# A change to a kernel

A Trainium2 kernel in Tile. Each change is traced through the code before it is run; then its result is given, and at the end why.

## The inputs

From the reference program:

~~~python
D_MODEL = 1024
BATCH = 1
SEQ = 1024
DEPTH = 1
DEC_BATCH = 1
DEC_SEQ = 256
PAST_LEN = 128
N_FGROUPS = 4
FGROUP_DIM = 64
F_WIDTH = N_FGROUPS * FGROUP_DIM
N_HEADS = 6
QK_NOPE_DIM = 128
QK_ROPE_DIM = 64
V_HEAD_DIM = 128
QK_HEAD_DIM = QK_NOPE_DIM + QK_ROPE_DIM
Q_LORA_RANK = 384
KV_LORA_RANK = 256
ATTN_WIDTH = N_HEADS * V_HEAD_DIM
MIX_WIDTH = F_WIDTH + ATTN_WIDTH
IN_WIDTH = F_WIDTH + Q_LORA_RANK + KV_LORA_RANK + QK_ROPE_DIM
D_FF = ((8 * D_MODEL // 3 + 255) // 256) * 256
ROPE_THETA = 10000.0
EPS = 1e-6
Q_BLOCK = 128
SM_SCALE = 1.0 / math.sqrt(QK_HEAD_DIM)
kernel_name = "fnet_mla_parallel_encoder"
_drawn_inputs = setup_inputs
def setup_inputs(seed: int = 0) -> dict:
    key = jax.random.key(seed)
    ks = jax.random.split(key, 16)
    f32 = jnp.float32
    def w(k, shape, fan_in):
        return jax.random.normal(k, shape, f32) * (fan_in ** -0.5)
    def gain(k, shape):
        return 1.0 + 0.02 * jax.random.normal(k, shape, f32)
    return {
        "x_prompt": jax.random.normal(ks[0], (BATCH, SEQ, D_MODEL), f32),
        "x_sample": jax.random.normal(ks[1], (DEC_BATCH, DEC_SEQ, D_MODEL), f32),
        "norm_mix_g": gain(ks[2], (DEPTH, D_MODEL)),
        "w_in": w(ks[3], (DEPTH, D_MODEL, IN_WIDTH), D_MODEL),
        "q_norm_g": gain(ks[4], (DEPTH, Q_LORA_RANK)),
        "w_q_up": w(ks[5], (DEPTH, Q_LORA_RANK, N_HEADS * QK_HEAD_DIM), Q_LORA_RANK),
        "kv_norm_g": gain(ks[6], (DEPTH, KV_LORA_RANK)),
        "w_kv_up": w(ks[7], (DEPTH, KV_LORA_RANK, N_HEADS * (QK_NOPE_DIM + V_HEAD_DIM)), KV_LORA_RANK),
        "w_out": w(ks[8], (DEPTH, MIX_WIDTH, D_MODEL), MIX_WIDTH),
        "norm_ffn_g": gain(ks[9], (DEPTH, D_MODEL)),
        "w_gate": w(ks[10], (DEPTH, D_MODEL, D_FF), D_MODEL),
        "w_up": w(ks[11], (DEPTH, D_MODEL, D_FF), D_MODEL),
        "w_down": w(ks[12], (DEPTH, D_FF, D_MODEL), D_FF),
        "final_norm_g": gain(ks[13], (D_MODEL,)),
    }
def setup_inputs(seed=0):
    import zlib
    import numpy as np
    out = dict(_drawn_inputs(seed))
    spreads = {}
    factors = {'norm_mix_g': 6.766,
     'q_norm_g': 8.0,
     'kv_norm_g': 8.0,
     'norm_ffn_g': 4.049,
     'final_norm_g': 2.742}
    for name, (base, spread) in spreads.items():
        noise = np.random.default_rng([zlib.crc32(name.encode()), seed]).standard_normal(out[name].shape)
        drawn = base * np.exp(spread * noise) if base else spread * noise
        out[name] = __import__('jax').numpy.asarray(drawn.astype(out[name].dtype))
    for name, factor in factors.items():
        out[name] = (out[name] * factor).astype(out[name].dtype)
    return out
~~~

## The kernel

This version passes the check below. Parts that the changes do not touch are left out, as marked.

~~~python
import math
from contextlib import ExitStack
import concourse.bass as bass
import concourse.tile as tile
from concourse import mybir
from concourse._compat import with_exitstack
from concourse.masks import make_identity
F32 = mybir.dt.float32
F32R = mybir.dt.float32r
AF = mybir.ActivationFunctionType
ALU = mybir.AluOpType
AX = mybir.AxisListType
P = 128
D = 1024
T = 1280
S0, S1 = 1024, 256
TC = [(0, 512), (512, 512), (1024, 256)]
KD = D // P
FW, QR, KVR, RD, VD = 256, 384, 256, 64, 128
H = 6
KQ, KKV = QR // P, KVR // P
DFF = 2816
NF = DFF // P
EPS = 1e-6
SM = 1.0 / math.sqrt(192.0)
def f(ap):
    return ap.bitcast(F32)
@with_exitstack
def encoder_kernel(ctx, tc, A, out):
# ... lines 30 to 40 left out
    sb = ctx.enter_context(tc.tile_pool(name="sb", bufs=1))
    ps = ctx.enter_context(tc.tile_pool(name="ps", bufs=1, space=bass.MemoryType.PSUM))
    dr = ctx.enter_context(tc.tile_pool(name="dr", bufs=1, space=bass.MemoryType.DRAM))
    n_w, n_s = 9, 60
    uid, flip = [0], [0]
    def nm(s):
        uid[0] += 1
        return f"{s}_{uid[0]}"
    def wtile(shape, dt, s="w"):
        return sb.tile(shape, dt, tag="w", bufs=n_w, name=nm(s))
    def vtile(shape, dt, s="v"):
        return sb.tile(shape, dt, tag="s", bufs=n_s, name=nm(s))
    def pair(n, s):
        if n <= 256:
            t = vtile([P, 2, n], F32R, s)
            return (t[:, 0, :], t[:, 1, :])
        return (vtile([P, n], F32R, s), vtile([P, n], F32R, s))
    def sl(hl, a, b):
        return (hl[0][:, a:b], hl[1][:, a:b])
    def tmp(shape, dt=F32, s="tmp"):
        return sb.tile(shape, dt, tag="tmp", bufs=5, name=nm(s))
    def wraw(n):
        return sb.tile([P, n], F32, tag="wraw", bufs=4, name=nm("wraw"))
    def araw(shape):
        return vtile(shape, F32, "araw")
    def bank(n=512, s="mm"):
        return ps.tile([P, n], F32, tag="mm", bufs=4, name=nm(s))
    def big(s="sc"):
        flip[0] ^= 1
        return ps.tile([P, 1024], F32, tag=f"sc{flip[0]}", bufs=1, name=nm(s))
    def act_copy(o, i, scale=None):
        if scale is None:
            nc.scalar.activation(o, i, AF.Copy)
        else:
            nc.scalar.activation(o, i, AF.Copy, scale=scale)
    def sub_lo(eng, o, i, hi):
        eng.tensor_tensor(o, i, f(hi), op=ALU.subtract)
    def split_ps(hl, src):
        act_copy(hl[0], src)
        sub_lo(nc.vector, hl[1], src, hl[0])
    def mm3(o, L, R, first, last, again=False, whole=False):
        n = o.shape[-1]
        parts = [slice(0, 256), slice(256, 512)] if n == 512 and not whole else [slice(0, n)]
        for i, (a, b) in enumerate(((0, 0), (0, 1), (1, 0))):
            for j, c in enumerate(parts):
                end = last and i == 2 and j == len(parts) - 1
                nc.tensor.matmul(o[:, c], L[a], R[b][:, c], start=first and i == 0 and j == 0, stop=end, skip_group_check=again)
    nc.scalar.preload_act_table_set("natural_log_exp_and_others")
    ident = sb.tile([P, P], F32, name="ident")
    make_identity(nc, ident)
    ones_r = sb.tile([P, P], F32R, name="ones_r")
    nc.vector.memset(f(ones_r), 1.0)
    eps = sb.tile([P, 1], F32, name="eps")
    nc.vector.memset(eps, EPS)
    gains = sb.tile([P, 31], F32, name="gains")
# ... lines 96 to 99 left out
    alt = sb.tile([P, 2], F32R, name="alt")
# ... lines 101 to 103 left out
    r2 = sb.tile([P, 256], F32, name="r2")
    rcol = sb.tile([P, 10], F32, name="rcol")
    krst, krt, krw = {}, {}, {}
    def wload(src, n):
        r = wraw(n)
        nc.sync.dma_start(r, src)
        return r
    def wsplit(r, n):
        t = wtile([P, 2, n], F32R, "whl")
        act_copy(t[:, 0, :], r)
        sub_lo(nc.gpsimd, t[:, 1, :], r, t[:, 0, :])
        return t
    class Weights:
        def __init__(self, specs):
            self.specs, self.raw, self.hl, self.nl, self.ns, self.end = specs, {}, {}, 0, 0, len(specs)
        def load(self, upto):
            while self.nl < min(upto, self.end):
                src, n = self.specs[self.nl]
                self.raw[self.nl] = wload(src, n)
                self.nl += 1
        def split(self, upto, ahead=2):
            while self.ns < min(upto, len(self.specs)):
                self.load(self.ns + 1)
                self.hl[self.ns] = wsplit(self.raw.pop(self.ns), self.specs[self.ns][1])
                self.ns += 1
                self.load(self.ns + ahead)
        def get(self, i):
            assert i in self.hl, i
            return self.hl[i]
    class Rstd:
        def __init__(self, acc, n, dim):
            self.acc, self.n, self.dim, self.out = acc, n, dim, None
        def pre(self):
            self.hl = pair(self.n, "ssq")
            act_copy(self.hl[0], self.acc)
            sub_lo(nc.vector, self.hl[1], self.acc, self.hl[0])
        def sum(self, b):
            n = self.n
            if isinstance(self.acc, list):
                for i, q in enumerate(self.acc):
                    nc.tensor.matmul(b[:, :n], f(ones_r), q, start=i == 0, stop=i == len(self.acc) - 1)
            else:
                nc.tensor.matmul(b[:, :n], ones_r, self.hl[0], start=True, stop=False)
                nc.tensor.matmul(b[:, :n], ones_r, self.hl[1], start=False, stop=True)
        def mid(self, b=None):
            n = self.n
            if b is None:
                b = bank()
                self.sum(b)
            a = vtile([P, n], F32, "ln")
            nc.scalar.activation(a, b[:, :n], AF.Ln, bias=eps, scale=1.0 / self.dim)
            r0 = vtile([P, n], F32, "r0")
            nc.scalar.activation(r0, a, AF.Exp, scale=-0.5)
            self.t = (b, a, r0)
        def post_op(self, i):
            n = self.n
            b, a, r0 = self.t
            if i == 0:
                self.v = vtile([P, n], F32, "var")
                nc.vector.tensor_scalar(self.v, b[:, :n], 1.0 / self.dim, EPS, op0=ALU.mult, op1=ALU.add)
            elif i == 1:
                nc.vector.tensor_tensor(a, r0, r0, op=ALU.mult)
            elif i == 2:
                nc.vector.scalar_tensor_tensor(a, a, -0.5, self.v, op0=ALU.mult, op1=ALU.mult)
            else:
                self.r = vtile([P, n], F32, "rstd") if self.out is None else self.out
                nc.vector.scalar_tensor_tensor(self.r, a, 1.5, r0, op0=ALU.add, op1=ALU.mult)
        def post(self):
            for i in range(4):
                self.post_op(i)
            return self.r
    WA, WB, wa2, wb2, wr = [None] * KD, [None] * KD, [None], [None], {}
    X, xr, xacc = {}, {}, {}
    def load_w(k):
        wr[k] = wraw(960)
        for c0, c1 in ((0, 512), (512, 960)) if k == 0 else ((0, 960),):
            nc.sync.dma_start(wr[k][:, c0:c1], A["w_in"][k * P : (k + 1) * P, c0:c1])
            if c0 == 0 and k < 2:
                load_x(0, k)
    def split_w(k, part):
        if part == 0:
            if k % 2 == 0:
                wa2[0] = wtile([P, 2, 2, 512], F32R, "wA")
            t = WA[k] = wa2[0][:, k % 2]
            r = wr[k][:, 0:512]
        else:
            if k % 2 == 0:
                wb2[0] = wtile([P, 2, 2, 448], F32R, "wB")
            t = WB[k] = wb2[0][:, k % 2]
            r = wr[k][:, 512:960]
# ... lines 194 to 196 left out
    def load_x(t, k):
        t0, n = TC[t]
        xr[t, k] = araw([P, n])
        nc.sync.dma_start(xr[t, k], A["x"][k * P : (k + 1) * P, t0 : t0 + n])
    def split_x(t, k, eng):
# ... lines 202 to 210 left out
        else:
            s = tmp([P, n])
            nc.scalar.activation(s, r, AF.Square)
            nc.gpsimd.tensor_tensor(xacc[t], xacc[t], s, op=ALU.add)
    def wcol(k, c0, c1):
        if c1 <= 512:
            return (WA[k][:, 0, c0:c1], WA[k][:, 1, c0:c1])
        return (WB[k][:, 0, c0 - 512 : c1 - 512], WB[k][:, 1, c0 - 512 : c1 - 512])
    NPJ = KQ + KKV
    rb, aout, raws, cacc, CN, U = {}, {}, {}, {}, {}, {}
    xch, cch = {}, {}
    def phase_A(t, hooks={}):
        n = TC[t][1]
        b0, b1, m4 = big(), big(), bank()
        outs = [b0[:, 0:n], b0[:, 512 : 512 + n], b1[:, 0:n], b1[:, 512 : 512 + n], m4[:, :n]]
        for k in range(KD):
            hooks.get(k, lambda: None)()
            for m in range(NPJ):
                mm3(outs[m], wcol(k, m * P, (m + 1) * P), X[t, k], k == 0, k == KD - 1)
        aout[t] = outs
    def x_pre(t):
        xch[t] = Rstd(xacc.pop(t), TC[t][1], D)
        xch[t].pre()
    def x_mid(t):
        xch[t].mid()
    def x_post(t):
        rb[t] = xch[t].post()
    def evac_A(t):
        n = TC[t][1]
        accs = [None, None]
        for m in range(NPJ):
# ... lines 242 to 244 left out
            i = 0 if m < KQ else 1
            s = tmp([P, n]) if accs[i] is not None else vtile([P, n], F32, "cacc")
            nc.scalar.activation(s, c, AF.Square)
            if accs[i] is None:
                accs[i] = s
            else:
                nc.gpsimd.tensor_tensor(accs[i], accs[i], s, op=ALU.add)
        cch[t] = [Rstd(accs[0], n, QR), Rstd(accs[1], n, KVR)]
    def c_pre(t):
        for ch in cch[t]:
            ch.pre()
    def c_mid(t):
        for ch in cch[t]:
            ch.mid()
    def c_post(t):
        for ch in cch[t]:
            ch.post()
    def c_norm(t, m):
        i, j, g = (0, m, g_q) if m < KQ else (1, m - KQ, g_kv)
        c = raws.pop((t, m))
        nc.vector.scalar_tensor_tensor(c, c, g[:, j : j + 1], cch[t][i].r, op0=ALU.mult, op1=ALU.mult)
        o = pair(TC[t][1], "cn")
        act_copy(o[0], c)
        sub_lo(nc.gpsimd, o[1], c, o[0])
        CN[t, m] = o
    ub, UQ, FU, EU, eu2 = {}, {}, {}, {}, [None]
    def proj_U(t, j):
        b = bank()
        for k in range(KD):
            w = WB[k]
            L = sl(X[t, k], j * P, (j + 1) * P)
            mm3(b[:, :320], L, (w[:, 0, 128:448], w[:, 1, 128:448]), k == 0, k == KD - 1)
        ub[t, j] = b
# ... lines 278 to 294 left out
    def rope_k(t):
# ... lines 296 to 298 left out
        kr = krw.pop(t)
        ca, sa = tmp([P, nj, 2, 32]), tmp([P, nj, 2, 32])
        for o, c in ((ca, 0), (sa, 1)):
            cs = rope_cs[:, i : i + nj, c : c + 1, :].broadcast_to([P, nj, 2, 32])
# ... lines 303 to 311 left out
    def fold_U(q, eng):
# ... lines 313 to 325 left out
        if q % 2:
            eu2[0] = wtile([P, 2, 2, 512], F32R, "E")
        t = eu2[0][:, (q - 1) % 2]
        o = EU[q - 1] = (t[:, 0, :], t[:, 1, :])
        eng.tensor_copy(o[0], e)
        sub_lo(eng, o[1], e, o[0])
    def rcols(t):
        t0, n = TC[t]
        b = bank()
        nj = n // P
        for j in range(nj):
            nc.tensor.transpose(b[:, 32 * j : 32 * j + 32], rb[t][0:32, j * P : (j + 1) * P], ident[0:32, 0:32])
        nc.vector.tensor_copy(
            rcol[:, t0 // P : t0 // P + nj], b[:, 0 : 32 * nj].rearrange("p (j c) -> p j c", c=32)[:, :, 0]
        )
# ... lines 341 to 343 left out
    iq = len(wspec)
    wspec += [(A["wq"][:, 768 * i : min(768 * (i + 1), 3456)], min(768, 3456 - 768 * i)) for i in range(5)]
    ib = len(wspec)
    wspec += [(A["basis"][n * P : (n + 1) * P, :], 1024) for n in range(2)] + [(A["basis_s"], 512)]
    ikv += [len(wspec), len(wspec) + 1]
    wspec += wkv[1:]
    io = len(wspec)
    wspec += [(A["w_out"][m * P : (m + 1) * P, :], 1024) for m in range(8)] * 2
    idn = len(wspec)
    wspec += [(A["w_down"][ff * P : (ff + 1) * P, :], 1024) for ff in range(NF)]
    W = Weights(wspec)
    W.end = idn
    def kr_transpose(t):
        t0, n = TC[t]
        b = bank()
        for j in range(n // P):
            src = krt[t][:, j].rearrange("p a c -> p (a c)")
            nc.tensor.transpose(b[:, j * P : (j + 1) * P], src, ident)
        krst[t] = vtile([P, n], F32R, "krst")
        act_copy(krst[t][0:64, :], b[0:64, :n])
        h = tmp([P, n], F32R)
        act_copy(h[64:128, :], b[64:128, :n])
        nc.vector.tensor_tensor(krst[t][64:128, :], b[64:128, :n], f(h[64:128, :]), op=ALU.subtract)
    def late_consts():
        nc.sync.dma_start(rope_cs.rearrange("p a b c -> p (a b c)"), A["rope"])
        d = tmp([P, 256])
        nc.sync.dma_start(d, A["dft"])
        act_copy(dft[0], d)
        sub_lo(nc.gpsimd, dft[1], d, dft[0])
# ... lines 373 to 456 left out
    x_post(1)
    W.split(2)
    proj_U(1, 1)
    rcols(1)
    evac_A(1)
    W.split(4)
    evac_U(1, 0)
    evac_U(1, 1)
# ... lines 465 to 471 left out
    for h in range(H):
        for t, (t0, n) in enumerate(TC):
            qd[h, t, 0] = dr.tile([P, n], F32, name=f"qn{h}_{t}")
            if h % 2 == 0:
                qd[h // 2, t, 1] = dr.tile([P, n], F32, name=f"qr{h}_{t}")
    def wq_piece(p, c):
        t = W.get(iq + p // 2)
        o = (p % 2) * 384
        return (t[:, 0, o + c[0] : o + c[1]], t[:, 1, o + c[0] : o + c[1]])
# ... lines 481 to 493 left out
    def q_nope(t, h):
        t0, n = TC[t]
        b = bank()
        for k in range(KQ):
            mm3(b[:, :n], wq_piece(3 + h, (k * P, (k + 1) * P)), CN[t, k], k == 0, k == KQ - 1)
        s = tmp([P, n])
        act_copy(s, b[:, :n])
        nc.scalar.dma_start(qd[h, t, 0], s)
    mixd = {}
    for c in range(8):
        for t, (t0, n) in enumerate(TC):
            mixd[c, t] = dr.tile([P, n], F32, name=f"mix{c}_{t}")
    def store_mix(c, t, s):
        nc.gpsimd.dma_start(mixd[c, t], s)
    def channel_dft(c, half, lo_hl, hi_hl, tl):
# ... lines 509 to 517 left out
        mm3(s[:, 0:2], Dc, sl(hi_hl, 0, 2), True, True)
        bs = tmp([P, half])
        act_copy(bs, b[:, :half])
        y = [tmp([P, half]) for _ in range(2)]
        act_copy(y[0][:, 0:1], a[:, 0:1])
        act_copy(y[1][:, 0:1], s[:, 0:1])
        def put(i, o, k0, k1, step):
            ks = slice(k0, k1, step)
            n = abs(k1 - k0)
            op = ALU.add if i else ALU.subtract
            nc.vector.tensor_tensor(y[i][:, o : o + n], a[:, ks], bs[:, ks], op=op)
# ... lines 529 to 540 left out
    rd = {(h, t): dr.tile([1, TC[t][1]], F32, name=f"rs{h}_{t}") for h in range(H) for t in range(3)}
    Kn, Vt, Q, qraw, late = {}, {}, {}, {}, []
    def flush(part=None):
        for i in (0, 1):
            if part in (None, i):
                for fns in late:
                    fns[i]()
        if part != 0:
            late.clear()
    def kproj(h, t, now=True):
        t0, n = TC[t]
        w = W.get(ikv[h // 2])
        b = bank()
        for kk in range(KKV):
            o = (h % 2) * 256 + kk * P
            mm3(b[:, :n], (w[:, 0, o : o + P], w[:, 1, o : o + P]), CN[t, KQ + kk], kk == 0, kk == KKV - 1)
        k = Kn[h, t] = pair(n, "kn")
        late.append((lambda: act_copy(k[0], b[:, :n]), lambda: sub_lo(nc.vector, k[1], b[:, :n], k[0])))
        if now:
            flush()
    def vproj(hp, t, j, now=True):
        t0, n = TC[t]
        w = W.get(ikv[hp])
        b = bank()
        for kk in range(KKV):
            L = sl(CN[t, KQ + kk], j * P, (j + 1) * P)
# ... lines 567 to 579 left out
    def qload(h, t):
        t0, n = TC[t]
        rn, rr = araw([P, n]), araw([P, n])
        nc.sync.dma_start(rn, qd[h, t, 0])
        for g in range(4):
            o = 64 * (g % 2) + 32 * (h % 2)
            nc.sync.dma_start(rr[32 * g : 32 * g + 32, :], qd[h // 2, t, 1][o : o + 32, :])
        qraw[h, t] = (rn, rr)
    def qsplit(h, t, i):
        r = qraw[h, t][i]
        q = pair(TC[t][1], "q")
        act_copy(q[0], r)
        sub_lo(nc.gpsimd, q[1], r, q[0])
        Q.setdefault((h, t), []).append(q)
    MX, mxraw = {}, {}
    KEPT = {(H - 2, 0), (H - 1, 0), (H - 1, 1), (H - 1, 2)}
    MOVED = {(h, t) for h in range(H - 1) for t in (0, 1)}
    LAG = 6
    QL, QS, READY0 = 3, 1, 4
    def mload(c, t):
        t0, n = TC[t]
        mxraw[c, t] = araw([P, n])
        nc.sync.dma_start(mxraw[c, t], mixd[c, t])
    def msplit(c, t, eng):
        r = mxraw.pop((c, t))
        o = pair(TC[t][1], "mx")
        act_copy(o[0], r)
        sub_lo(eng, o[1], r, o[0])
        MX[c, t] = o
    class Block:
        def __init__(self, h, t):
            self.h, self.t = h, t
            self.n = TC[t][1]
            self.nq = self.n // P
            self.keys = (0, 1) if t < 2 else (2,)
            self.nk = sum(TC[kt][1] for kt in self.keys) // P
            self.P, self.done = {}, 0
            self.acc, self.sc, self.nb = None, {}, {}
            self.moved = (h, t) in MOVED
            self.parts, self.Y, self.ready = [], [], None
# ... lines 620 to 636 left out
        def maximum(self, i):
            b, w = self.sc[i]
            mx = sb.tile([P, 1], F32, tag="mx", bufs=6, name=nm("mx"))
            nc.vector.tensor_reduce(mx, b[:, :w], axis=AX.X, op=ALU.max)
            nb = sb.tile([P, 1], F32, tag="nb", bufs=6, name=nm("nb"))
            nc.vector.tensor_scalar(nb, mx, -SM, None, op0=ALU.mult)
            self.nb[i] = nb
        def exp(self, i):
            b, w = self.sc.pop(i)
            if i == 0:
                self.sums = sb.tile([P, 4, 2], F32, tag="sm", bufs=4, name=nm("sm"))
            sm = self.sums[:, i, :]
            self.done += 1
            if not self.moved:
                if i % 2 == 0:
                    make = wtile if w > 256 else vtile
                    self.parts.append(make([P, 2, w], F32, "P"))
                self.P[i] = self.parts[i // 2][:, i % 2]
                nc.scalar.activation(self.P[i], b[:, :w], AF.Exp, bias=self.nb[i], scale=SM, accum_out=sm[:, 0:1])
                return
            if i == 0:
                self.parts = [wtile([P, 2, 8, 4, 32], F32, "P") for _ in range(2)]
            src = b.rearrange("p (k c j) -> p k c j", c=4, j=32)
            for a in range(2):
# ... lines 661 to 664 left out
        def inverse(self):
            r = sb.tile([P, 4], F32, tag="rs", bufs=4, name=nm("rs"))
            q = self.nq
            if self.moved:
                nc.vector.tensor_tensor(r[:, :q], self.sums[:, :q, 0], self.sums[:, :q, 1], op=ALU.add)
                nc.vector.reciprocal(r[:, :q], r[:, :q])
            else:
                nc.vector.reciprocal(r[:, :q], self.sums[:, :q, 0])
            nc.sync.dma_start(rd[self.h, self.t].rearrange("o (q p) -> p (o q)", p=P), r[:, :q])
        def spread(self):
            self.r = vtile([P, self.n], F32, "r")
            nc.sync.dma_start(self.r, rd[self.h, self.t].broadcast_to([P, self.n]))
        def move(self, a):
            if a % 2 == 0:
                self.Y.append(wtile([P, 2, 8, 4, 32], F32, "Y"))
            for c in range(4):
                nc.sync.dma_start(
                    self.Y[a // 2][32 * c : 32 * c + 32, a % 2], self.parts[c // 2][32 * a : 32 * a + 32, c % 2]
                )
        def squares(self, kp):
            o = wraw(1024)
            for a in range(2):
                src = self.Y[a][:, :, 2 * kp : 2 * kp + 2].rearrange("p a k q i -> p (k q) a i")
                dst = o.rearrange("p (k a i) -> p k a i", a=4, i=32)[:, :, 2 * a : 2 * a + 2, :]
                nc.vector.transpose(dst, src)
            return o[:, 0:512], o[:, 512:1024]
        def trans(self, kc):
            b = bank()
            for j in range(self.nq):
                nc.tensor.transpose(b[:, j * P : (j + 1) * P], self.P[j][:, kc * P : (kc + 1) * P], ident)
            return b[:, : self.n]
        def pv(self, kc, pt):
# ... lines 697 to 701 left out
            if kc == self.nk - 1:
                s = tmp([P, self.n])
                nc.vector.tensor_tensor(s, self.acc[:, : self.n], self.r, op=ALU.mult)
                if (self.h, self.t) in KEPT:
# ... lines 706 to 711 left out
    S = [(n, i) for n, b in enumerate(blocks) for i in range(b.nq)]
    V = [(b, kp) for b in blocks for kp in range(b.nk // 2)]
# ... lines 714 to 717 left out
    def at(s, fn):
        extra.setdefault(s, []).append(fn)
    for n, b in enumerate(blocks):
        if n + 1 < len(blocks):
            nx = blocks[n + 1]
            at(max(first[n] - QL, 0), lambda nx=nx: qload(nx.h, nx.t))
            for i in range(2):
                at(first[n + 1] - 2 - QS + i, lambda nx=nx, i=i: qsplit(nx.h, nx.t, i))
        if b.t == 1 and b.h % 2 == 0 and b.h + 2 < H:
            at(first[n], lambda h=b.h: W.load(ikv[h // 2 + 1] + 1))
            at(first[n] + 6, lambda h=b.h: W.split(ikv[h // 2 + 1] + 1, 0))
        if b.t == 1:
            h = b.h + 1
# ... lines 731 to 736 left out
            else:
                for c in range(6):
                    at(first[n] + 1 + c // 2, lambda c=c: mload(c, 0))
                    at(first[n] + 3 + c // 2, lambda c=c: msplit(c, 0, nc.vector))
                at(first[n] + 4, lambda: W.split(io + 2))
    pend, prev, turned, moves, count = [], None, [], [], 0
    stores, fresh, short = [], [], []
    def store():
        for s in stores:
            nc.sync.dma_start(*s)
        stores[:] = fresh
        fresh.clear()
    def shift(k):
        for _ in range(min(k, len(moves))):
            b, a = moves.pop(0)
            b.move(a)
    def step(cur, more=()):
# ... lines 754 to 757 left out
        heads, short[:] = short[:], []
        while V and room > 0:
            b, kp = V[0]
            if kp == 0 and b.t < 2 and b.done == b.nq and b not in heads and (not b.moved or count >= b.ready):
                heads.append(b)
            if b.moved and b.ready is not None and count >= b.ready:
                pop = V.pop(0)
                room -= 1
            elif not b.moved and b.done == b.nq and len(new) < 3:
                V.pop(0)
                new += [(b, kc, b.trans(kc)) for kc in (2 * kp, 2 * kp + 1)]
                room -= b.nq / 4
                if b.nq == 4 and len(new) > 2: room = 0
            else:
                break
# ... lines 773 to 781 left out
        for pt, (b, kc, src) in zip(pts, new):
            sub_lo(nc.gpsimd if b.moved and kc % 2 else nc.vector, pt[1], src, pt[0])
        if pop is not None:
            b, kp = pop
# ... lines 786 to 810 left out
        if cur is not None:
            shift(2 if full else 1)
    rope = wtile([P, 2, 1024], F32, "rope")
    rope_c, rope_s = rope[:, 0], rope[:, 1]
    nc.sync.dma_start(rope_c, A["rope_c"])
# ... lines 816 to 821 left out
    q_rope(1, 0)
    cch[1][0].post()
    q_nope(0, 1)
    q_rope(1, 2)
# ... lines 826 to 829 left out
    c_norm(1, 2)
    cch[1][1].post()
    kproj(0, 0)
    q_nope(0, 2)
# ... lines 834 to 839 left out
    c_norm(1, 4)
    q_rope(1, 1)
    qsplit(0, 0, 0)
    qsplit(0, 0, 1)
    W.split(5)
    fold_U(0, nc.vector)
    q_nope(1, 1)
    q_rope(2, 1)
    fold_U(1, nc.vector)
    W.split(6)
    kr_transpose(1)
    q_nope(1, 2)
    kproj(0, 1)
    q_nope(2, 2)
    fold_U(2, nc.vector)
    fold_U(3, nc.vector)
    W.split(ib + 1)
    more = [(t, h) for h in range(3, H) for t in (0, 2, 1)]
    vp = [(t, j) for t in range(3) for j in range(TC[t][1] // P)]
    for s in range(4):
        step(S[s], extra.get(s, ()))
        if s == 3:
            W.split(ib + 2)
            step(None)
        for a in more[9 * s // 4 : 9 * (s + 1) // 4]:
            q_nope(*a)
        vproj(0, *vp[s])
        if s == 0:
            fold_U(4, nc.vector)
    W.split(ib + 3, 0)
    R, Rh = [], {}
    for c in range(2):
        r = big()
        for j in range(2):
            w = W.get(ib + j)
            for q in range(4):
                qs = slice(q * 256, (q + 1) * 256)
                L = sl(EU[q], j * 256 + c * P, j * 256 + (c + 1) * P)
                mm3(r[:, qs], L, (w[:, 0, qs], w[:, 1, qs]), j == 0 and q % 2 == 0, False)
        w = W.get(ib)
        o0, o1 = sl(EU[2], c * P, (c + 1) * P)
        mm3(r[:, 0:256], (o0[0:1], o1[0:1]), (w[0:1, 0, 768:1024], w[0:1, 1, 768:1024]), False, True)
        o = r[:, 512:514]
        for j in range(2):
            for e in sl(EU[0], j * 256 + c * P, j * 256 + (c + 1) * P):
                nc.tensor.matmul(o, e, alt, start=False, stop=False)
        nc.tensor.matmul(o, o0[0:1], alt[0:1], start=False, stop=False)
        nc.tensor.matmul(o, o1[0:1], alt[0:1], start=False, stop=True)
        for hf in range(2):
            Rh[c, hf] = pair(512, "R")
            src = r[:, hf * 512 : (hf + 1) * 512].rearrange("p (a k) -> p a k", a=2)
            split_ps([x.rearrange("p (k a) -> p a k", a=2) for x in Rh[c, hf]], src)
        if c == 0:
            for a in vp[4:7]:
                vproj(0, *a)
    shift(4)
    ws = W.get(ib + 2)
    Rs = [bank(), bank()]
    for c in range(2):
        for n in range(2):
            L = sl(U[n], c * P, (c + 1) * P)
            mm3(Rs[c][:, :256], L, (ws[:, 0, n * 256 : (n + 1) * 256], ws[:, 1, n * 256 : (n + 1) * 256]), n == 0, n == 1)
        Rh[c, 2] = pair(256, "Rs")
        split_ps(Rh[c, 2], Rs[c][:, :256])
    channel_dft(0, 512, Rh[0, 0], Rh[0, 1], (0, 1))
    for a in vp[7:10]:
        vproj(0, *a)
    channel_dft(1, 512, Rh[1, 0], Rh[1, 1], (0, 1))
    for c in range(2):
        r = Rh[c, 2]
        at(5 + c, lambda c=c, r=r: channel_dft(c, 128, sl(r, 0, 128), sl(r, 128, 256), (2,)))
    blocks[0].ready = count + READY0
    for s in range(4, len(S)):
        step(S[s], extra.get(s, ()))
    while (7, 0) not in MX:
        step(None)
    store()
    store()
    Ha, Hb, HV, hacc, HN = {}, {}, {}, {}, {}
    hd = [dr.tile([P, 1024], F32, name=f"hd{m}") for m in range(8)]
    hd2 = dr.tile([P, 8, 256], F32, name="hd2")
    def hview(m, t):
        if (m, t) in HV:
            return HV[m, t]
        if t < 2:
            return Ha[m // 2][:, m % 2, t * 512 : (t + 1) * 512]
        return Hb[0][:, m, :]
    def square_sum(acc, m, t):
        n = TC[t][1]
        if m == 0:
            acc[t] = vtile([P, n], F32, "hacc")
            nc.scalar.activation(acc[t], hview(m, t), AF.Square)
        else:
            q = tmp([P, n])
            nc.scalar.activation(q, hview(m, t), AF.Square)
            nc.gpsimd.tensor_tensor(acc[t], acc[t], q, op=ALU.add)
    xres = {}
    def load_res(m, t):
        t0, n = TC[t]
        xres[m, t] = araw([P, n])
        nc.sync.dma_start(xres[m, t], A["x"][m * P : (m + 1) * P, t0 : t0 + n])
    def out_proj(w, m, t):
        n = TC[t][1]
        b = bank()
        for c in range(8):
            mm3(b[:, :n], (w[:, 0, c * P : (c + 1) * P], w[:, 1, c * P : (c + 1) * P]), MX[c, t], c == 0, c == 7)
        if t == 0 and m % 2 == 0:
            Ha[m // 2] = wtile([P, 2, 1024], F32, "h")
        elif t == 2 and m == 0:
            Hb[0] = wtile([P, 8, 256], F32, "hb")
        nc.vector.tensor_tensor(hview(m, t), b[:, :n], xres.pop((m, t)), op=ALU.add)
        square_sum(hacc, m, t)
        if t == 1:
            nc.sync.dma_start(hd[m], Ha[m // 2][:, m % 2, :])
        elif t == 2 and m == 7:
            nc.sync.dma_start(hd2, Hb[0])
    hch = {}
    def scaled(o, m, t):
        g = g_ffn[:, m : m + 1]
        nc.vector.scalar_tensor_tensor(o, hview(m, t), g, hch[t].r, op0=ALU.mult, op1=ALU.mult)
    def split(o, c, eng):
        act_copy(o[0], c)
        sub_lo(eng, o[1], c, o[0])
        return o
    B = {k: [None] * 4 for k in ("B11", "B21", "B22", "T1", "T2", "T3", "T4")}
    C0 = {}
    def low(c):
        return (None, c)
    def split_block(k, eng):
        for j, (h, c) in enumerate(B[k]):
            B[k][j] = split((vtile([P, 512], F32R, "b") if h is None else h, vtile([P, 512], F32R, "b")), c, eng)
    def chunk0(m):
        C0[m] = vtile([P, 512], F32, "c")
        scaled(C0[m], m, 0)
    def parts0(m):
        B["B21" if m > 3 else "B11"][m % 4] = split(pair(512, "b"), C0[m], nc.gpsimd if m > 3 else nc.vector)
    def plain2(m):
        g = g_ffn[:, m : m + 1]
        o = HN[m, 2] = pair(256, "hn")
        act_copy(o[0], hview(m, 2), scale=g)
        nc.vector.scalar_tensor_tensor(o[1], hview(m, 2), g, f(o[0]), op0=ALU.mult, op1=ALU.subtract)
    load_res(0, 0)
    for m in range(8):
        W.split(io + m + 2)
        load_res(m + 1, 0) if m < 7 else load_res(0, 1)
        out_proj(W.get(io + m), m, 0)
        step(None)
        mload(m, 1) if m < 7 else None
        mload(m, 2) if m < 7 else None
        if m:
            msplit(m - 1, 1, nc.vector)
            msplit(m - 1, 2, nc.vector)
    assert not V and not pend
    hch[0] = Rstd(hacc[0], 512, D)
    hch[0].pre()
    for m in range(10):
        W.split(min(io + 8 + m + 2, idn))
        if m < 8:
            load_res(m + 1, 1) if m < 7 else None
            out_proj(W.get(io + 8 + m), m, 1)
        if m == 7:
            hch[1] = Rstd(hacc[1], 512, D)
            hch[1].pre()
        if m > 0 and m < 9:
            load_res(m - 1, 2)
        if m == 9:
            hch[1].mid()
        if m > 1:
            out_proj(W.get(io + 6 + m), m - 2, 2)
            plain2(m - 2)
        if m == 0:
            hch[0].mid()
            hch[0].post()
        elif m < 5:
            chunk0(m - 1)
            chunk0(m + 3)
        for k in {4: (0,), 5: (1,), 6: (2, 3), 7: (4,), 8: (5, 6), 9: (7,)}.get(m, ()):
            parts0(k)
    NB = NF // 2
    ad = {(f_, t): dr.tile([P, 512], F32, name=f"a{f_}_{t}") for f_ in range(NF) for t in range(2)}
    ad2 = [dr.tile([P, 512], F32, name=f"b{fp}") for fp in range(NB)]
    FIRST = ("A11", "A12", "A21", "A22")
    LATE = ("S2", "S1", "S3", "S4", "A22")
    NAMES = ("A11", "A21", "S2", "S1", "A12", "S3", "S4", "A22")
    seq = [(0, k, n) for n in FIRST + LATE for k in (0, 1)]
    seq += [(fp, k, n) for fp in range(1, NB) for k in (0, 1) for n in NAMES]
    raws2, piece, sums, done = {}, {}, {}, [0]
    def load_pair(q):
        if q < 2 * NB and q not in raws2:
            src = A["w_up" if q % 2 else "w_gate"]
            raws2[q] = [wload(src[f_ * P : (f_ + 1) * P, :], 1024) for f_ in (q // 2 * 2, q // 2 * 2 + 1)]
    def prep(upto):
        while done[0] < min(upto, len(seq)):
            n = done[0]
            fp, k, name = seq[n]
            q = 2 * fp + k
            load_pair(q)
            ra, rb = raws2[q]
            blk = {"A11": ra[:, :512], "A12": ra[:, 512:], "A21": rb[:, :512], "A22": rb[:, 512:]}
            blk |= {"S3": blk["A11"], "S1": blk["A21"], "S4": blk["A12"], "S2": sums.get(q)}
            eng = nc.vector if fp else nc.gpsimd
            def made(o, x, y, op):
                eng.tensor_tensor(blk[o], blk[x], blk[y], op=op)
            if name == "S2":
                made("S3", "A11", "A21", ALU.subtract)
                made("S1", "A21", "A22", ALU.add)
                blk["S2"] = sums[q] = tmp([P, 512])
                made("S2", "A22", "S3", ALU.subtract)
            elif name == "S4":
                made("S4", "A12", "S2", ALU.subtract)
            if n % 2 == 0:
                piece["tile"] = wtile([P, 2, 2, 512], F32R, "wo")
            o = piece["tile"][:, n % 2]
            piece[n] = split((o[:, 0], o[:, 1]), blk[name], nc.gpsimd)
            done[0] += 1
            if name == "A22" and (fp or n > 8):
                load_pair(q + 2)
    state = {}
    def block_product(o, L, R, first, last, again=None):
        for j in range(4):
            ks = slice(j * P, (j + 1) * P)
            mm3(o, (L[0][:, ks], L[1][:, ks]), R[j], first and j == 0, last and j == 3, not first if again is None else again)
    def rest(n):
        fp, k, name = seq[n]
        if name not in FIRST:
            return
        st, L = state[fp, k], piece[n]
        if name == "A11":
            st["G"] = bank()
        i, h = int(name[1]) - 1, int(name[2]) - 1
        R = [HN[4 * h + j, 2] for j in range(4)]
        block_product(st["G"][:, i * 256 : (i + 1) * 256], L, R, name == "A11", i == 1 or h == 1, i == 1)
        if name == "A22":
            g = st["2"] = tmp([P, 2, 256])
            r = hch[2].r.rearrange("p (o n) -> p o n", o=1).broadcast_to([P, 2, 256])
            nc.vector.tensor_tensor(g, st["G"].rearrange("p (o n) -> p o n", o=2), r, op=ALU.mult)
            g = st["2"] = g.rearrange("p o n -> p (o n)")
            if k == 0:
                nc.scalar.activation(g, g, AF.Silu)
            else:
                put(ad2[fp], g, state[fp, 0]["2"])
    def put(dst, o, g):
        nc.vector.tensor_tensor(g, g, o, op=ALU.mult)
        nc.sync.dma_start(dst, g)
    def run(n):
        fp, k, name = seq[n]
        L = piece[n]
        st = state.setdefault((fp, k), {})
        gate = state[fp, 0]
        fa, fb = 2 * fp, 2 * fp + 1
        add = lambda o, x, y: nc.vector.tensor_tensor(o, x, y, op=ALU.add)
        def finish(key, dst):
            if k == 0:
                nc.scalar.activation(st[key], st[key], AF.Silu)
            else:
                put(dst, st[key], gate[key])
        if name == "A11":
            xy = big()
            st["X"], st["Y"] = xy[:, :512], xy[:, 512:]
            block_product(st["X"], L, B["B11"], True, True)
            if fp:
                e = wtile([P, 4, 512], F32, "e")
                st["12"], st["21"], st["22"], st["11"] = (e[:, i] for i in range(4))
            else:
                st["12"] = tmp([P, 512])
            act_copy(st["12"], st["X"])
        elif name == "S2":
            block_product(st["Y"], L, B["T2"], True, True)
            if not fp:
                e = wtile([P, 2, 512], F32, "e")
                st["21"], st["22"] = (e[:, i] for i in range(2))
            add(st["21"], st["12"], st["Y"])
        elif name == "S1":
            st["Z"] = bank()
            block_product(st["Z"], L, B["T1"], True, True)
            add(st["22"], st["21"], st["Z"])
        elif name == "A12":
            block_product(st["X"], L, B["B21"], False, True)
            if k == 0:
                if not fp:
                    st["11"] = tmp([P, 512])
                nc.scalar.activation(st["11"], st["X"], AF.Silu)
            else:
                put(ad[fa, 0], st["X"], gate["11"])
        elif name == "S3":
            block_product(st["Y"], L, B["T3"], True, True)
            add(st["22"], st["22"], st["Y"])
            finish("22", ad[fb, 1])
        elif name == "S4":
            block_product(st["Z"], L, B["B22"], False, True)
            add(st["12"], st["21"], st["Z"])
            finish("12", ad[fa, 1])
        elif name == "A22":
            block_product(st["Y"], L, B["T4"], False, True)
            add(st["21"], st["21"], st["Y"])
            finish("21", ad[fb, 0])
    load_pair(0)
    load_pair(1)
    prep(4)
    run(0)
    run(1)
    hch[1].post()
    for j in range(4):
        B["T3"][j], B["B22"][j] = low(vtile([P, 512], F32, "c")), low(vtile([P, 512], F32, "c"))
        scaled(B["T3"][j][1], j, 1)
        scaled(B["B22"][j][1], j + 4, 1)
    hch[2] = Rstd(hacc[2], 256, D)
    hch[2].out = r2
    hch[2].pre()
    run(2)
    hch[2].mid()
    prep(8)
    def combine(o, x, y):
        nc.vector.tensor_tensor(o, x, y, op=ALU.subtract)
    t4, t4r = wtile([P, 4, 512], F32R, "t4"), wtile([P, 4, 512], F32, "t4r")
    for j in range(4):
        ca, cb = B["T3"][j][1], B["B22"][j][1]
        B["T1"][j] = low(C0.pop(j))
        combine(B["T1"][j][1], ca, B["T1"][j][1])
        B["T2"][j] = low(vtile([P, 512], F32, "c"))
        combine(B["T2"][j][1], cb, B["T1"][j][1])
        B["T4"][j] = (t4[:, j], t4r[:, j])
        combine(t4r[:, j], C0.pop(j + 4), B["T2"][j][1])
    split_block("T2", nc.vector)
    run(3)
    hch[2].post()
    rest(0)
    rest(2)
    split_block("T1", nc.vector)
    rest(1)
    rest(3)
    prep(10)
    for j in range(4):
        combine(B["T3"][j][1], B["B22"][j][1], B["T3"][j][1])
    for n in range(4, 8):
        rest(n)
    prep(14)
    split_block("T3", nc.vector)
    run(8)
    run(9)
    split_block("B22", nc.vector)
    run(10)
    run(11)
    split_block("T4", nc.vector)
    for n in range(12, len(seq)):
        prep(n + 6)
        run(n)
        if seq[n][0]:
            rest(n)
    AT, araws = {}, {}
    def load_a(fp):
        for f_ in (2 * fp, 2 * fp + 1):
            for t in range(2):
                araws[f_, t] = araw([P, 512])
                nc.sync.dma_start(araws[f_, t], ad[f_, t])
        araws[2 * fp, 2] = araw([P, 512])
        nc.sync.dma_start(araws[2 * fp, 2], ad2[fp])
    def split_a(fp, t):
        for f_ in (2 * fp, 2 * fp + 1)[: 2 if t < 2 else 1]:
            o = split(pair(512, "at"), araws.pop((f_, t)), nc.vector)
            if t < 2:
                AT[f_, t] = o
            else:
                AT[f_, 2], AT[f_ + 1, 2] = sl(o, 0, 256), sl(o, 256, 512)
    def down(fps, m, t):
        o = bank()[:, : TC[t][1]]
        fs = [f_ for fp in fps for f_ in (2 * fp, 2 * fp + 1)]
        for f_ in fs:
            w = W.get(idn + f_)
            mm3(o, (w[:, 0, m * P : (m + 1) * P], w[:, 1, m * P : (m + 1) * P]), AT[f_, t], f_ == fs[0], f_ == fs[-1])
        if fs[0] == 0:
            if t < 2:
                HV[m, t] = vtile([P, 512], F32, "h2")
            elif m % 2 == 0:
                h2 = vtile([P, 2, 256], F32, "h2")
                HV[m, 2], HV[m + 1, 2] = h2[:, 0], h2[:, 1]
            if m % 2:
                act_copy(HV[m, t], o)
            else:
                nc.vector.tensor_copy(HV[m, t], o)
        else:
            nc.vector.tensor_tensor(hview(m, t), hview(m, t), o, op=ALU.add)
    hres = {}
    def load_h(m):
        for t in range(2):
            hres[m, t] = araw([P, 512])
            nc.sync.dma_start(hres[m, t], hd[m][:, t * 512 : (t + 1) * 512])
        hres[m, 2] = araw([P, 256])
        nc.sync.dma_start(hres[m, 2], hd2[:, m, :])
    def add_res(m):
        for t in range(3):
            nc.gpsimd.tensor_tensor(HV[m, t], HV[m, t], hres.pop((m, t)), op=ALU.add)
    LAST = (NB - 3, NB - 2, NB - 1)
    load_a(0)
    for t in range(3):
        split_a(0, t)
    W.end = len(wspec)
    W.split(idn + 2)
    load_a(1)
    for fp in range(LAST[0]):
        final = fp == LAST[0] - 1
        for t in range(3):
            split_a(fp + 1, t)
            if final and t:
                split_a(fp + 1 + t, 0)
            for m in range(8):
                down((fp,), m, t)
                if t == 0 and m == 2:
                    W.split(idn + 2 * fp + 4)
                if m == 0 and (t == 0 if final else t == 1):
                    load_a(fp + 2)
                if m == 1 and t == 1 and final:
                    load_a(fp + 3)
                if final and t == 1 and m == 5 or final and t == 2 and m == 2:
                    W.split(idn + 2 * fp + 4 + 2 * t)
                if t == 1 and m == 4:
                    load_h(fp)
                if t == 0 and m == 0 and 0 < fp:
                    add_res(fp - 1)
    fch, facc, hg = {}, {}, {}
    def out_norm(t, ms, on_pool=False):
        t0, n = TC[t]
        k = len(ms)
        o = vtile([P, k, n], F32, "o")
        for i, m in enumerate(ms):
            g = g_fin[:, m : m + 1]
            if on_pool:
                nc.gpsimd.tensor_tensor(o[:, i], hg[t, m], fch[t].r, op=ALU.mult)
            else:
                nc.vector.scalar_tensor_tensor(o[:, i], hview(m, t), g, fch[t].r, op0=ALU.mult, op1=ALU.mult)
        nc.sync.dma_start(out[ms[0] * P : (ms[-1] + 1) * P, t0 : t0 + n].rearrange("(k p) n -> p k n", p=P), o)
    def scale_h(t, m):
        hg[t, m] = vtile([P, TC[t][1]], F32, "hg")
        act_copy(hg[t, m], hview(m, t), scale=g_fin[:, m : m + 1])
    def end_chunk(t):
        fch[t] = Rstd(facc[t], TC[t][1], D)
        fch[t].pre()
    add_res(LAST[0] - 1)
    for m in range(8):
        down(LAST, m, 0)
        if m in (1, 4):
            split_a(LAST[1 + m // 4], 1)
        square_sum(facc, m, 0)
    end_chunk(0)
    split_a(LAST[1], 2)
    for m in range(8):
        down(LAST, m, 1)
        square_sum(facc, m, 1)
        if m == 1:
            fch[0].mid()
        if m == 2:
            fch[0].post()
            split_a(LAST[2], 2)
            for k in range(4, 8):
                scale_h(0, k)
        if 2 < m < 7:
            out_norm(0, (m - 3,))
            out_norm(0, (m + 1,), True)
    end_chunk(1)
    sq, b2 = [], None
    for m in range(8):
        down(LAST, m, 2)
        sq.append(vtile([P, 256], F32, "sq"))
        nc.scalar.activation(sq[m], hview(m, 2), AF.Square)
        if m == 1:
            fch[1].mid()
        if m == 2:
            fch[1].post()
            for k in range(4, 8):
                scale_h(1, k)
            b2 = bank()
        if 2 < m < 7:
            out_norm(1, (m - 3,))
            out_norm(1, (m + 1,), True)
        if m > 1:
            for i in ((0, 1) if m == 2 else (m - 1,)):
                nc.tensor.matmul(b2[:, :256], f(ones_r), sq[i], start=i == 0, stop=False)
        if m == 6:
            for k in (5, 6):
                scale_h(2, k)
    nc.tensor.matmul(b2[:, :256], f(ones_r), sq[7], start=False, stop=True)
    fch[2] = Rstd(None, 256, D)
    fch[2].mid(b2)
    scale_h(2, 7)
    fch[2].post()
    out_norm(2, (5, 6), True)
    out_norm(2, (0, 1))
    out_norm(2, (2, 3))
    out_norm(2, (4,))
    out_norm(2, (7,), True)
def _order():
    import numpy as np
    a = np.arange(256)
    b = np.concatenate([[256], np.arange(511, 256, -1)])
    return np.concatenate([a, b, a + 512, b + 512])
def _layout(inputs):
    import numpy as np
    c = np.ascontiguousarray
    g = lambda n: np.asarray(inputs[n])
    order = _order()
    x = np.concatenate([g("x_prompt")[0][order], g("x_sample")[0]], axis=0).T
    w_in = g("w_in")[0]
    w_in = np.concatenate([w_in[:, 256:640], w_in[:, 640:896], w_in[:, 0:256], w_in[:, 896:960]], axis=1)
    gains = np.concatenate(
        [g(n).reshape(-1, 128).T for n in ("norm_mix_g", "q_norm_g", "kv_norm_g", "norm_ffn_g", "final_norm_g")],
# ... lines 1345 to 1354 left out
    def basis(n):
        ph = np.outer(np.arange(n), np.arange(n)) % n * (2 * np.pi / n)
        h = n // 2
        return (np.concatenate([np.cos(ph[:, : h + 1]), np.sin(ph[:, 1:h])], axis=1) / np.sqrt(n)).astype(np.float32)
# ... lines 1359 to 1386 left out
def kernel(**inputs):
    import numpy as np
    import concourse.bacc as bacc
    from concourse.bass_utils import run_bass_kernel_spmd as run
    arrays = _layout(inputs)
    nc = bacc.Bacc("TRN2", target_bir_lowering=False, num_devices=1, dynamic_dma_scratch_size=2048)
    A = {
        n: nc.dram_tensor(f"in_{n}", a.shape, mybir.dt.from_np(a.dtype), kind="ExternalInput").ap()
        for n, a in arrays.items()
    }
    out = nc.dram_tensor("out_t", (D, T), F32, kind="ExternalOutput").ap()
    with tile.TileContext(nc) as tc:
        encoder_kernel(tc, A, out)
    r = run(nc, [{f"in_{n}": a for n, a in arrays.items()}], core_ids=[0])
    y = np.ascontiguousarray(np.asarray(r.results[0]["out_t"]).T)
    prompt = np.empty_like(y[:S0])
# ... lines 1403 to 1405 left out
~~~

## The check

Each version is built for the chip and then run in the instruction-level simulator with its race detector on. The run must end, and the outputs must be finite and agree with the reference within bounds. A version can fail by a data race, a semaphore race, a deadlock, NaN or inf, wrong values, a read of memory that it has not written, or a refusal by the build. The simulator fills memory that was never written with NaN and refuses most reads of bytes that still belong to an earlier tile. Tile gives a tile its slot at its first write; tiles of one tag take their slots in the order in which the code first writes them, while other ready work may be reordered; a deadlock over slots is found when the kernel is built.

## Change 1, to the kernel above

~~~diff
--- before.py
+++ after.py
@@ -992,29 +992,6 @@
     assert not V and not pend
     hch[0] = Rstd(hacc[0], 512, D)
     hch[0].pre()
-    for m in range(10):
-        W.split(min(io + 8 + m + 2, idn))
-        if m < 8:
-            load_res(m + 1, 1) if m < 7 else None
-            out_proj(W.get(io + 8 + m), m, 1)
-        if m == 7:
-            hch[1] = Rstd(hacc[1], 512, D)
-            hch[1].pre()
-        if m > 0 and m < 9:
-            load_res(m - 1, 2)
-        if m == 9:
-            hch[1].mid()
-        if m > 1:
-            out_proj(W.get(io + 6 + m), m - 2, 2)
-            plain2(m - 2)
-        if m == 0:
-            hch[0].mid()
-            hch[0].post()
-        elif m < 5:
-            chunk0(m - 1)
-            chunk0(m + 3)
-        for k in {4: (0,), 5: (1,), 6: (2, 3), 7: (4,), 8: (5, 6), 9: (7,)}.get(m, ()):
-            parts0(k)
     NB = NF // 2
     ad = {(f_, t): dr.tile([P, 512], F32, name=f"a{f_}_{t}") for f_ in range(NF) for t in range(2)}
     ad2 = [dr.tile([P, 512], F32, name=f"b{fp}") for fp in range(NB)]
@@ -1070,7 +1047,7 @@
         R = [HN[4 * h + j, 2] for j in range(4)]
         block_product(st["G"][:, i * 256 : (i + 1) * 256], L, R, name == "A11", i == 1 or h == 1, i == 1)
         if name == "A22":
-            g = st["2"] = tmp([P, 2, 256])
+            g = st["2"] = (tmp if fp else vtile)([P, 2, 256], F32)
             r = hch[2].r.rearrange("p (o n) -> p o n", o=1).broadcast_to([P, 2, 256])
             nc.vector.tensor_tensor(g, st["G"].rearrange("p (o n) -> p o n", o=2), r, op=ALU.mult)
             g = st["2"] = g.rearrange("p o n -> p (o n)")
@@ -1133,50 +1110,76 @@
             block_product(st["Y"], L, B["T4"], False, True)
             add(st["21"], st["21"], st["Y"])
             finish("21", ad[fb, 0])
-    load_pair(0)
-    load_pair(1)
+    LNEXP = "natural_log_exp_and_others"
+    for m in range(9):
+        W.split(min(io + 8 + m + 2, idn))
+        if m < 8:
+            load_res(m + 1, 1) if m < 7 else None
+            load_res(m, 2)
+            out_proj(W.get(io + 8 + m), m, 1)
+        if m == 7:
+            hch[1] = Rstd(hacc[1], 512, D)
+            hch[1].pre()
+        if m == 8:
+            hch[1].mid()
+        if m > 0:
+            out_proj(W.get(io + 7 + m), m - 1, 2)
+            plain2(m - 1)
+        if m == 0:
+            hch[0].mid()
+            hch[0].post()
+        elif m < 5:
+            chunk0(m - 1)
+            chunk0(m + 3)
+        for k in {4: (0,), 5: (1,), 6: (2,), 7: (3,), 8: (4, 5, 6, 7)}.get(m, ()):
+            parts0(k)
+        if m == 6:
+            load_pair(0)
+        if m == 7:
+            load_pair(1)
+            prep(2)
+    hch[2] = Rstd(hacc[2], 256, D)
+    hch[2].out = r2
+    hch[2].pre()
     prep(4)
+    hch[1].post()
     run(0)
-    run(1)
-    hch[1].post()
+    hch[2].mid()
     for j in range(4):
         B["T3"][j], B["B22"][j] = low(vtile([P, 512], F32, "c")), low(vtile([P, 512], F32, "c"))
         scaled(B["T3"][j][1], j, 1)
         scaled(B["B22"][j][1], j + 4, 1)
-    hch[2] = Rstd(hacc[2], 256, D)
-    hch[2].out = r2
-    hch[2].pre()
-    run(2)
-    hch[2].mid()
+    run(1)
     prep(8)
     def combine(o, x, y):
         nc.vector.tensor_tensor(o, x, y, op=ALU.subtract)
-    t4, t4r = wtile([P, 4, 512], F32R, "t4"), wtile([P, 4, 512], F32, "t4r")
     for j in range(4):
         ca, cb = B["T3"][j][1], B["B22"][j][1]
         B["T1"][j] = low(C0.pop(j))
         combine(B["T1"][j][1], ca, B["T1"][j][1])
         B["T2"][j] = low(vtile([P, 512], F32, "c"))
         combine(B["T2"][j][1], cb, B["T1"][j][1])
+    run(2)
+    run(3)
+    t4, t4r = wtile([P, 4, 512], F32R, "t4"), wtile([P, 4, 512], F32, "t4r")
+    for j in range(4):
         B["T4"][j] = (t4[:, j], t4r[:, j])
         combine(t4r[:, j], C0.pop(j + 4), B["T2"][j][1])
+    prep(10)
     split_block("T2", nc.vector)
-    run(3)
     hch[2].post()
-    rest(0)
-    rest(2)
+    for n in (0, 2, 4, 6):
+        rest(n)
     split_block("T1", nc.vector)
-    rest(1)
-    rest(3)
-    prep(10)
+    for n in (1, 3, 5, 7):
+        rest(n)
+    prep(12)
     for j in range(4):
         combine(B["T3"][j][1], B["B22"][j][1], B["T3"][j][1])
-    for n in range(4, 8):
-        rest(n)
-    prep(14)
     split_block("T3", nc.vector)
     run(8)
     run(9)
+    prep(14)
     split_block("B22", nc.vector)
     run(10)
     run(11)
@@ -1186,6 +1189,7 @@
         run(n)
         if seq[n][0]:
             rest(n)
+    nc.scalar.preload_act_table_set(LNEXP)
     AT, araws = {}, {}
     def load_a(fp):
         for f_ in (2 * fp, 2 * fp + 1):
~~~

### Trace

1. The hunks, in order.
   - The `for m in range(10)` loop is removed after `hch[0].pre()`. It touched tags "w", "wraw", "s", "tmp" and "mm".
   - `rest`: for `fp == 0`, `st["2"]` moves from tag "tmp" to tag "s", shape [P, 2, 256] F32 (2 KiB).
   - The loop returns after `run`'s definition as `range(9)`. `load_res(m, 2)` is earlier, the t=2 projection lags by one instead of two, and the `parts0` table differs. `load_pair(0)` is at m=6; `load_pair(1)` and `prep(2)` are at m=7 (tags "wraw", "w").
   - The first MLP block is reordered: `run(0..3)`, the `hch[1]`/`hch[2]` steps, the T1/T2 combines split from T4, `rest` by parity, and prep stages 4, 8, 10, 12, 14.
   - `nc.scalar.preload_act_table_set(LNEXP)` is added before the down projection.

2. Names. The moved loop calls `load_pair`, `prep` and `parts0`, all defined above it. `seq`, `piece`, `sums`, `done` and `raws2` are bound above as well. `prep` writes through `done[0]`, so no rebinding arises. `rest` resolves `put` at call time, after its definition. `vtile([P, 2, 256], F32)` fits `vtile(shape, dt, s="v")`.

3. Residuals and weights.
   - m=0: `load_res(1,1)`, `load_res(0,2)`, and `out_proj(W.get(io+8),0,1)` pops (0,1), loaded before the loop.
   - m=1: `out_proj(W.get(io+8),0,2)` pops (0,2), loaded at m=0.
   - m=4: weights io+12 and io+11, residuals (4,1) and (3,2), both loaded.
   - m=7: `load_res(7,2)`; io+15 for t=1, io+14 for t=2.
   - m=8: io+15 for row 7, t=2. `t == 2 and m == 7` then stores `hd2`.
   
   Every key is present, and each weight index matches its output row. `HN[m,2]` is made for m=0..7.

4. Is `hacc[1]` complete at `hch[1].pre()`? It follows `out_proj(...,7,1)` at m=7. `hacc[2]` is complete after m=8, and `hch[2].pre()` comes after the loop. `hch[2].out = r2` precedes `post`.

5. Tag "w", 9 slots of 8 KiB. In the loop `Ha` holds 4 and `Hb` 1 from m=1. At trip m the weights io+7+m, io+8+m and io+9+m overlap, so the peak is 8. At m=7 `prep(2)` follows the last use of io+14. Live are 4 Ha, Hb and io+15, so wo0 is the seventh. After m=8, `Hb` and io+15 have no later reader; `prep(4)` adds wo1, giving 6.
   `scaled(..., j, 1)` and `scaled(..., j+4, 1)` are the last reads of Ha, and they precede `prep(8)`. There wo0..wo3 are 4 live tiles.

6. Continuing: `t4r` is first written by `combine(t4r[:, j], ...)`, while `t4` is first written only in `split_block("T4")`. wo0..3, `t4r` and wo4 from `prep(10)` make 6. The eight `rest` calls finish wo0..wo3. `prep(12)` adds wo5, `run(8)` and `run(9)` each add an `e`, and `prep(14)` adds wo6. Live are t4r, wo4 or its successor, wo5, wo6, e and e: at most 6, then 7 with `t4`. At n=12 the tiles are those of the old code. Nine slots are never exceeded, even counting every tile to its last reader in code order.

7. Tag "wraw", 4 slots. `W.split` at m=5 splits io+14 and loads no further than `self.end = idn`. At m=6 it splits io+15, before `load_pair(0)`. No w_out raw tile has a reader after that line. The pairs take 2 + 2 = 4. The next request is `load_pair(q+2)` at n=16, after the last read of pair 0, as `if name == "A22" and (fp or n > 8)` fixes. Do the in-place S3 and S1 writes damage anything? For `fp == 0` they occur at n=8 and n=9, after pieces 0..7 were split by the end of `prep(8)`. Tile orders the write after those readers.

8. Tag "tmp", 5 slots. `run(0)` and `run(1)` hold `st["12"]` twice; `run(2)` adds `st["11"]`, whose last read is `put(ad[fa, 0], st["X"], gate["11"])` in `run(3)`. Both S2 sums arrive in `prep(10)`, after `run(3)`, so the total is 4. The former fifth, `st["2"]`, is now on "s". No wait can close on itself.

9. Tag "s", 60 slots. At m=7 before the t=1 projection: MX t=1 16, MX t=2 8, xres 3, hacc 2, HN 6, C0 8, B11 6; that is 49. At m=8 all B21 pairs are made in one trip: by then MX t=1 (16 tiles) is done. B11 8, B21 8, C0 8, HN 8, MX t=2 8 at most, plus under 6 for residual, sums and `hch[1]`, stay under 50. After `run(1)` T3, B22 and T2 add 12 to B11 8, HN 8, B21 8 and C0 8: 44, and a few. Splitting T2 adds 8. There is room.

10. PSUM. `hch[1].mid()` keeps one "mm" bank until `hch[1].post()`; out_proj(7,2) uses a second for a while, and `hch[2].mid()` takes one after that post. G for k=0 and G for k=1 follow `hch[2].post()`. At most 3 of 4 are held. Z banks come at `run(10)` and `run(11)`, with both G already read.
    Accumulation: `run(2)` adds A12 onto X with start False. X's bank was started in `run(0)`, and Y's S2 start is in the other bank of `big()`. G starts only at A11. The i=1 half is written by `rest(4)` onto clear bits, which the Trainium skill, "PSUM — Partial Sum Buffer", says overwrites. The order 0,2,4,6 and 1,3,5,7 keeps each G bank's own sequence intact.

11. Strassen values. T1 = T3raw − C0[j] and T2 = B22raw − T1 precede T4 = C0[j+4] − T2. Does T4 read T2 before it becomes a low half? `combine(t4r[:, j], C0.pop(j + 4), B["T2"][j][1])` is above `split_block("T2")`, so it reads the full value. T3 is replaced by B22 − T3 after T1 used it and before either is split. C0 is popped after all `parts0`: table entries 0,1,2,3 at m=4..7 and 4..7 at m=8. B11 is full before `run(0)`, B21 before `run(2)`.

12. Pieces before use: run 0,1 and 2,3 after `prep(4)`/`prep(8)`; rest 4..7 after `prep(8)`; run 8,9 after `prep(10)`; run 10,11 after `prep(12)`; run 12 after `prep(18)`. `rest(6)` uses `hch[2].r` after its post, and `rest(7)` reads `state[0,0]["2"]`, written by `rest(6)`.

13. The added table preload names the set that the first preload names. The Ln and Exp that follow belong to it. Silu between the two preloads already needed a switch. "ScalarE: Activation LUTs" says a compiler pass puts a load before each activation that needs one. How the builder places a second preload among scheduled instructions is not printed; it writes no tile.

14. Weighing: no missing producer, no slot count over its limit and no changed arithmetic was found. The riskiest new access is pair 0 and pair 1 filling all four wraw slots inside the projection loop; it is closed by `W.split(min(io + 8 + m + 2, idn))` at m=6, ahead of `load_pair(0)`. The small remainder is the second preload and the left-out parts of `step` and `split_x`. The forecast is a pass.

Verdict before the run: it passes the check (chance of passing: 87 in 100).

### Result

The version passed the check. It also gave the right result on a Trainium2 chip.

## Why change 1 passed

A near version deadlocked:

~~~text
DeadlockException: Deadlock detected!
Tile wraw_1501_7728 (needed by I-7729, InstDMACopy from kernel.py::109) is waiting for a slot of tag 'wraw' of pool 'sb' (bufs=4); all of that tag's slots are held by wraw_1392_7065, wraw_1393_7067, wraw_1404_7165, wraw_1405_7167.
Tile tmp_1472_7552 (needed by I-7553, InstTensorTensor from kernel.py::1052) is waiting for a slot of tag 'tmp' of pool 'sb' (bufs=5); all of that tag's slots are held by tmp_1426_7269, tmp_1439_7319, tmp_1449_7403, tmp_1451_7410, tmp_1471_7537.
If the tiles on a line above must be live at the same time, raise bufs= for their tag or give some of them another tag.
  line 1404, in kernel: with tile.TileContext(nc) as tc:
~~~

From that version to this one:

~~~diff
--- before.py
+++ after.py
@@ -1048,5 +1048,5 @@
         block_product(st["G"][:, i * 256 : (i + 1) * 256], L, R, name == "A11", i == 1 or h == 1, i == 1)
         if name == "A22":
-            g = st["2"] = tmp([P, 2, 256])
+            g = st["2"] = (tmp if fp else vtile)([P, 2, 256], F32)
             r = hch[2].r.rearrange("p (o n) -> p o n", o=1).broadcast_to([P, 2, 256])
             nc.vector.tensor_tensor(g, st["G"].rearrange("p (o n) -> p o n", o=2), r, op=ALU.mult)
@@ -1169,10 +1169,8 @@
     split_block("T2", nc.vector)
     hch[2].post()
-    rest(0)
-    rest(2)
-    rest(1)
-    rest(3)
+    for n in (0, 2, 4, 6):
+        rest(n)
     split_block("T1", nc.vector)
-    for n in range(4, 8):
+    for n in (1, 3, 5, 7):
         rest(n)
     prep(12)
~~~

The tight place was tag "tmp", with `bufs=5`. `run(0)` and `run(1)` each keep an `st["12"]`, and `prep(10)` adds two S2 sums, so four slots are held past the `rest` calls. `rest(6)` and `rest(7)` then each need an `st["2"]`, and the first lives until `put(ad2[fp], g, state[fp, 0]["2"])` in `rest(7)`. With both in "tmp" the demand is six.

The message fits this. Counting `nm` calls, tmp_1426 and tmp_1439 are likely the `st["12"]` tiles, tmp_1449 and tmp_1451 the sums, tmp_1471 the first `st["2"]`, and the refused tmp_1472 the second. The wraw line is likely the next weight pair waiting behind the four raw tiles of the first two.

The line `(tmp if fp else vtile)([P, 2, 256], F32)` takes both out of "tmp", leaving four held. The `rest` order also differs between the versions, and no run separates its share. The kernel before the change asked for the same six and still built. There a slot was likely freed early by scheduling, for instance a sum after its S4 subtraction; the exact closing edge of the near version's cycle is not printed.

The trace in hindsight. The forecast was right. Step 8 decided it: four "tmp" tiles stay live and `st["2"]` is no longer among them. Its words "The former fifth, `st["2"]`" are false: `rest(6)` and `rest(7)` each make one, so they were the fifth and sixth, one more than `bufs=5`. Step 14 ranked the wraw pairs as the riskiest access; the near version's tmp line shows a closer margin in step 8's tag. The counts in steps 5, 6, 7 and 10 recount correctly. The result settles step 13's doubt about the second table preload, and the chip run gives the right result there too. Step 14's remainder on `step` and `split_x` rested on left-out lines.

To carry over. When producer and consumer calls of a multi-slot tag are reordered, count every tile that a helper makes per call, here one `st["2"]` for each `k`, against `bufs`, including tiles kept until a later partner's call.
